# A change to a kernel

A Trainium2 kernel in raw Bass. Each change is traced through the code before it is run; then its result is given, and at the end why.

## The inputs

From the reference program:

~~~python
D_MODEL = 1024
BATCH = 1
SEQ = 256
DEPTH = 2
CHUNK = 64
N_META = 16
Q_BLOCK = 128
EPS = 1e-5
N_A_LAYERS = DEPTH // 2
N_B_LAYERS = DEPTH - N_A_LAYERS
DIFF_HEAD_DIM = 64
DIFF_HEADS = D_MODEL // (2 * DIFF_HEAD_DIM)
DIFF_V_DIM = 2 * DIFF_HEAD_DIM
ROPE_THETA = 500000.0
ROT_DIM = DIFF_HEAD_DIM // 4
MLA_HEADS = D_MODEL // 64
MLA_NOPE = 64
MLA_ROPE = 32
MLA_V = 64
Q_LORA = 3 * D_MODEL // 8
KV_LORA = D_MODEL // 4
MLA_ROPE_THETA = 10000.0
D_FF = 128 * ((8 * D_MODEL // 3 + 127) // 128)
CONV_W = 3
HEAD_DIM = 64
N_HEADS_A = D_MODEL // (2 * HEAD_DIM)
N_HEADS_B = D_MODEL // (2 * HEAD_DIM)
N_KV_B = N_HEADS_B // 4
N_HEADS_C = D_MODEL // HEAD_DIM
WINDOW_B = 128
DILATION_PAIRS = ((128, 1), (512, 4), (2048, 16))
BLOCK = 128
D_FF_2 = 4 * D_MODEL
EPS_2 = 1e-6
EVEN_IN_WIDTH = 3 * N_HEADS_A * HEAD_DIM + N_HEADS_B * HEAD_DIM + 2 * N_KV_B * HEAD_DIM
EVEN_MIX_WIDTH = (N_HEADS_A + N_HEADS_B) * HEAD_DIM
ODD_MIX_WIDTH = N_HEADS_C * HEAD_DIM
def setup_inputs(seed=0):
    out = dict(first_inputs(seed))
    for name, value in second_inputs(seed + 1).items():
        if name != "x":
            out[name + "_2"] = value
    return out
def setup_inputs(seed=0):
    import zlib
    import numpy as np
    out = dict(_drawn_inputs(seed))
    spreads = {}
    factors = {'a_sub_norm': 2.834,
     'kv_norm': 8.0,
     'kv_a_norm': 8.0,
     'b_attn_norm': 8.0,
     'b_q_a_norm': 8.0,
     'ffn_norm': 2.823,
     'ffn_conv_b': 8.0,
     'g_mix_2': 4.286,
     'a_q_gain_2': 8.0,
     'a_k_gain_2': 8.0,
     'b_q_gain_2': 8.0,
     'b_k_gain_2': 8.0,
     'c_q_gain_2': 8.0,
     'c_k_gain_2': 8.0,
     'b_sinks_2': 24.304}
    for name, (base, spread) in spreads.items():
        noise = np.random.default_rng([zlib.crc32(name.encode()), seed]).standard_normal(out[name].shape)
        drawn = base * np.exp(spread * noise) if base else spread * noise
        out[name] = __import__('jax').numpy.asarray(drawn.astype(out[name].dtype))
    for name, factor in factors.items():
        out[name] = (out[name] * factor).astype(out[name].dtype)
    return out
~~~

## The kernel

This version passes the check below. Parts that the changes do not touch are left out, as marked.

~~~python
from contextlib import ExitStack
import numpy as np
import concourse.bass as bass
from concourse import mybir
F32 = mybir.dt.float32
F32R = mybir.dt.float32r
ALU = mybir.AluOpType
ACT = mybir.ActivationFunctionType
AX = mybir.AxisListType
ds = bass.ds
P = 128
D = 1024
META = 16
SEQ = 256
T = META + SEQ
KC = D // P
# ... lines 17 to 43 left out
LINEARS = (
    ("a_in",     12, 1, 24,  8, 128,  256,    0, T,   "mix",   "A"),
# ... lines 46 to 78 left out
               + [(4, "v", m, 2, 512 * (m % 2)) for m in (4, 5, 0, 1, 2, 3)]
               + [(4 + g, k, g if k == "r" else 2 * g + m, kcs, at) for g in (1, 2, 3) for k, m, kcs, at in TWO_PAIRS])
LATENT_SIZES = (2048, 2048, 2048, 1664, 2048, 1664, 1664, 1664)
LIN_BANKS = {"a_in": ((0, 1, 2, 3, 5, 6), (0, 1)), "a_o": ((), (0, 1, 3, 4)),
             "e_in": ((0, 1, 6, 7), (0, 1)), "o_in": ((0, 1, 6, 3), (0, 1)),
             "b_in": ((0, 1, 2, 3, 4, 5) + (0, 1, 2) * 2, (0, 1)), "b_o": ((), (0, 1, 3, 4)),
# ... lines 85 to 91 stand in the diff
V_AT = (5, 6, 10, 12, 16, 18, 23, 25)
SUB_AT = (9, 11, 13, 17, 19, 21, 26, 28)
OUT_AT = (10, 12, 14, 18, 20, 22, 27, 29)
FIRST_AT = (0, 1, 6, 7)
PAIRS = 8
# ... lines 97 to 99 left out
def stages():
    made, sizes, turn, freed = {}, [], 0, {"A": 0, "D": 0, "G": HEAD}
    before = None
# ... lines 103 to 106 left out
        st.slot0, st.turn, st.before = len(sizes), turn, before
# ... lines 108 to 150 left out
def program(nc, tokens, weights, vecs, consts, even_bias, forget_w, out):
    ST, SIZES = stages()
    NSLOTS = len(SIZES)
    with ExitStack() as ctx:
        def sem(name):
            return ctx.enter_context(nc.semaphore(name))
        def sb(name, cols, dt=F32):
            return ctx.enter_context(nc.sbuf_tensor(name, [P, cols], dt))
# ... lines 159 to 182 left out
        both = sb("both", KC)
# ... lines 184 to 188 left out
        oA = overlay("A_", ("qk", 16 * T, F32), ("vT", 2 * T, F32), ("V", 2 * D, F32), ("Vm", D, F32), ("S", 4 * 416, F32),
# ... lines 190 to 195 left out
        oB = overlay("B_", ("k", 8 * T, F32), ("qn", 8 * T, F32), ("qr", 4 * T, F32), ("kr", T, F32), ("V", 2 * D, F32),
# ... lines 197 to 206 left out
        oE = overlay("E_", ("qk", 13 * SEQ, F32), ("V", 2 * 640, F32), *PAIR, ("bias", 16 * 384, F32), ("es", 16, F32), ("vT", SEQ, F32))
        oO = overlay("O_", ("qk", 16 * SEQ, F32), ("V", 2 * D, F32), *PAIR, ("fg", P, F32), ("fg_hi", P, F32R),
# ... lines 209 to 211 left out
        ps = ctx.enter_context(nc.psum_tensor("ps", [P, 8 * BANK], F32))
        def bank(b, lo=0, n=BANK, parts=slice(0, P)):
            return ps[parts, b * BANK + lo:b * BANK + lo + n]
        def c_(name, lo=0, n=None, parts=slice(0, P)):
            at = CST[name] + lo
# ... lines 217 to 233 left out
        mixed = sem("mixed")
# ... lines 235 to 272 left out
        x_rounded = sem("x_rounded")
# ... lines 274 to 287 left out
        x_rest = sem("x_rest")
# ... lines 289 to 305 left out
        freed = {"A": freedA, "D": freedD, "G": gated}
        def freed_by(st, turn):
# ... lines 308 to 310 left out
            if st.kind in ("mix", "latent"):
                by_d = turn in st.d_blocks
                e, n = "D" if by_d else "A", sum((s in st.d_blocks) == by_d for s in range(turn + 1))
# ... lines 314 to 335 left out
        def raw_x(x, gain, first, n, among=1, nth=0, of=None):
            p = Part()
            p.x, p.gain, p.first, p.n, p.among, p.nth = x, gain, first, n, among, nth
            if of is None:
                p.rounded, p.rest = take(x_rounded, KC * among), take(x_rest, KC * among)
            else:
                p.rounded, p.rest = of.rounded, of.rest
# ... lines 343 to 345 left out
        def split_x(chunks, x="x"):
            p = Part()
            p.x = x
            p.rounded, p.rest = take(x_rounded, chunks), take(x_rest, chunks)
# ... lines 350 to 354 left out
        def x_tile(p, which):
            return {"x": (x_hi, x_lo), "x2": (oX["x_hi"], oX["x_lo"])}[p.x][which]
        def heads(o, name, stage):
# ... lines 358 to 361 left out
            a.rdened, a.mixed, a.turned = take(rdened, PAIRS), take(mixed, PAIRS), take(turned, PAIRS)
# ... lines 363 to 365 left out
        def pairs(o, name, stage, vwidth):
# ... lines 367 to 369 left out
            a.end = MIX_AT[name][-1]
            a.scored, a.maxed, a.exped = take(scored, PAIRS), take(maxed, 4 * PAIRS), take(exped, 4 * PAIRS)
            a.rdened, a.mixed = take(rdened, PAIRS), take(mixed, PAIRS)
            a.pt_out, a.normed = take(pt_out, PAIRS), take(normed, PAIRS)
            if name == "B":
# ... lines 375 to 388 left out
        atA = heads(oA, "A", "a_in")
# ... lines 390 to 402 left out
        atB = pairs(oB, "B", "b_in", D)
# ... lines 404 to 412 left out
        atE = pairs(oE, "E", "e_in", 640)
        xE = split_x(KC, "x2")
# ... lines 415 to 418 left out
        atO = pairs(oO, "O", "o_in", D)
        xO = split_x(KC, "x2")
# ... lines 421 to 434 left out
        def unit_evicted(a, s):
            at = {0: (), 1: (0, 1)}.get(s, (s,))
            return [a.st.units.index(b) for b in at if b in a.st.units]
        def freed_d(st, s):
            return st.freed["D"] + st.d_blocks.index(s) + 1
        def unit_summed(a, s):
            later = range(2, 10) if a.name == "E" else (2,)
# ... lines 442 to 446 left out
        def q_of(a, n):
            return (8 + n if n < 4 else n - 4) if a.name == "E" else n
        def k_of(a, n):
            return (12 if n < 4 else n) if a.name == "E" else 8 + n
        def v_at(a, n, e):
            if a.name == "E":
                return 512 + 64 * e if n < 4 else 128 * (n - 4) + 64 * e
            return 128 * n + 64 * e
        def unit_of(a, block):
            return [qk_block(a, u) for u in range(a.n)].index(block)
        def v_blocks(a, n):
            at = v_at(a, n, 0)
            return max(i + 1 for i, q in enumerate([q for q in a.st.seq if q[1] == "v"])
                       if q[2] <= at < q[2] + a.st.width[q[0]])
        def pair_at(where, a, s):
            return [n for n, at in enumerate(where[a.name]) if at == s]
        def out_slot(k, c):
            return k // 4 * 2 + c // 4, (k % 4 * 4 + c % 4) * P
        def refills(st, s):
            out = []
            for j in range(st.slots):
                mine = [b for b, q in enumerate(st.seq) if q[0] == j]
                n = SIZES[st.slot0 + j + SPL]
                for half in range(2):
                    lo, hi = half * n // 2, (half + 1) * n // 2
                    users = [b for b in mine if lo < st.span[b][1] and hi > st.span[b][0]]
# ... lines 473 to 476 left out
        def from_x(p):
            return (lambda k, n: (x_tile(p, 0)[:, k * T:k * T + n], x_tile(p, 1)[:, k * T:k * T + n])), x_rest, \
                lambda k: p.rest + k + 1
        def from_raw(name):
            p = X[name]
            return (lambda k, n: (x_tile(p, 0)[:, k * T:k * T + n], x_tile(p, 1)[:, k * T:k * T + n])), x_rest, \
                lambda k: p.rest + raw_at(p, k)
# ... lines 484 to 486 left out
        src = {
# ... lines 488 to 493 left out
            "e_in": from_raw("mix0"), "e_o": from_x(xE),
# ... lines 495 to 497 left out
            "o_in": from_raw("mix1"), "f_o": from_x(xO),
        }
        SHUF = {"A": [(p + 8) % 16 if p < 16 else p for p in range(32)], "R": [(p + 16) % 32 for p in range(32)]}
        def freed_a(st, s):
            return st.freed["A"] + sum(b not in st.d_blocks for b in range(s + 1))
# ... lines 503 to 529 left out
        def _(sp):
            sp.dma_start(vec[:, 0:KC], vecs[:, 0:KC]).then_inc(gains_in, 16)
            def load(st, i, j):
# ... lines 533 to 539 left out
                if isinstance(i, int) and s == 0:
                    q = n // 4
                    sp.dma_start(raw[:, 0:2 * q], row[:, 0:2 * q]).then_inc(landed_first, 16)
                    for i, (lo, hi) in enumerate(((2, 4), (4, KC))):
                        sp.dma_start(h[:, lo * T:hi * T], tokens[:, lo * T:hi * T]).then_inc(tokens_in[i + 1], 16)
# ... lines 545 to 568 left out
        def _(pe):
            def passes(target, s, w_cols, xs, start, stop, parts=P):
                at = (s % SPL) * SLOT
                hi = w_hi[:, at + w_cols.start:at + w_cols.stop]
                lo = w_lo[:, at + w_cols.start:at + w_cols.stop]
                pe.matmul(target, hi, xs[0], start=start, stop=False)
                pe.matmul(target, hi, xs[1], start=False, stop=False)
                return pe.matmul(target, lo, xs[0], start=False, stop=stop)
            def slot(st, i, j, first):
# ... lines 578 to 591 left out
                for c, b in order:
# ... lines 593 to 615 left out
                    lo, n = 0, st.n
                    if st.kind == "gated" and b == 1 and st.layer == 1:
                        lo, n = META - st.first, SEQ
                    hi_x, lo_x = operand(kc, st.n)
                    xs = (hi_x[:, lo:lo + n], lo_x[:, lo:lo + n])
                    target = bank(bank_of(st, turn), 0, n, slice(0, st.mw))
                    w0 = c * st.width[j] + b * st.mw
                    mm = passes(target, s, slice(w0, w0 + st.mw), xs, kc == 0, kc == st.spg * st.kcs - 1)
                    if c == st.kcs - 1:
                        mm.then_inc(done, 1)
# ... lines 626 to 639 left out
            def mixed_part(st, s, c):
# ... lines 641 to 657 left out
                if kind == "qk":
                    mm = passes(bank(bank_of(st, s), 0, st.n), at, slice(w0, w1), x, c == 0, c == KC - 1)
                else:
# ... lines 661 to 664 left out
                    mm = pe.matmul(to, x[1], w_hi[:, at + w0:at + w1], start=False, stop=c == KC - 1)
                if c == KC - 1:
                    mm.then_inc(done, 1)
# ... lines 668 to 693 left out
            def latent_block(st, s, cs=None):
# ... lines 695 to 697 left out
                mm, last_half = None, None
                for c in range(kcs) if cs is None else cs:
# ... lines 700 to 722 left out
                    hi, lo = w_hi[:, at0 + w0:at0 + w0 + width], w_lo[:, at0 + w0:at0 + w0 + width]
                    if kind != "v":
                        mm = passes(to, slot_at, slice(w0, w0 + width), x, c == 0, c == kcs - 1)
# ... lines 726 to 735 left out
                    pe.matmul(to, x[0], lo, start=False, stop=False)
                    mm = pe.matmul(to, x[1], hi, start=False, stop=c == kcs - 1)
                if cs is None or kcs - 1 in cs:
                    mm.then_inc(done, 1)
            def latent_sum(b, blocks):
                pe.wait_ge(sq_made, blocks[-1] + 1)
                for m in blocks:
                    mm = pe.matmul(bank(b, 0, T), ones[:, :], oB["sq"][:, m * T:m * T + T], start=m == blocks[0], stop=m == blocks[-1])
                mm.then_inc(f_summed, 1)
# ... lines 745 to 756 left out
            def latent_scores(a, n):
# ... lines 758 to 771 left out
                for t, (col, nk) in enumerate(((0, 144), (144, T))):
# ... lines 773 to 777 left out
                    for e in range(2):
                        p, r = rope_rows_of(n, e), n // 2 * T
                        mm = pe.matmul(bank(3 + e, col, nk), oB["qr"][p, r + q0:r + q0 + P], oB["kr"][p, 0:nk],
                                       start=False, stop=True, tile_position=(p.start, 0))
                mm.then_inc(scored, 1)
            def latent_turn(a, n):
# ... lines 784 to 792 left out
                for e in range(2):
                    at = (n % 2 * 2 + e) * 416
                    for b, lo in enumerate((16, 160, 288)):
                        tr = pe.transpose(bank(5 + e, b * P, P), oB["S"][:, at + lo:at + lo + P], c_("ident", 0, P))
                tr.then_inc(turned, 1)
            def latent_mix(a, n):
# ... lines 799 to 804 left out
                if n:
                    pe.wait_ge(x_rest, xB.rest + n)
                vc = P * n
                for e in range(2):
                    at = 32 * (n // 2) + 4 * (n % 2) + 2 * e
                    pe.matmul(bank(7, 0, 2, slice(64 * e, 64 * e + 64)), oB["Vm"][0:META, vc + 64 * e:vc + 64 * e + 64],
                              oB["PTq"][0:META, at:at + 2], start=True, stop=True)
                for k, (lo, cols) in enumerate(((0, SEQ), (P, P))):
                    for e in range(2):
                        at = (n % 2 * 2 + e) * 384 + k * SEQ
                        pe.matmul(bank(7, 2 + lo, cols, slice(64 * e, 64 * e + 64)), oB["V"][:, k * D + vc + 64 * e:k * D + vc + 64 * e + 64],
                                  oB["PT"][:, at:at + cols], start=k == 0, stop=False)
                at = n % 2 * SEQ
                mm = pe.matmul(bank(7, 2, SEQ), oB["V3"][0:96, vc:vc + P], oB["PT3"][0:96, at:at + SEQ], start=False, stop=True)
                mm.then_inc(mixed, 1)
            def latent_steps(a, s):
                for n in pair_at(SCORES_AT, a, s):
                    latent_scores(a, n)
                for n in pair_at(TURN_AT, a, s):
                    latent_turn(a, n)
                for n in pair_at(MIX_AT, a, s):
# ... lines 826 to 841 left out
            def out_head(st, a, steps):
                pieces = [(b, c) for b in range(4) for c in range(4)] + [(b, c) for c in range(4, 8) for b in range(4)]
                for i, (b, c) in enumerate(pieces):
                    mm = out_part(st, a, b, c)
                    if a.name == "A" and (b, c) == (3, 3):
                        mm.then_inc(slot0_read, 1)
                    if i in PLACES[a.name]:
                        steps(PLACES[a.name].index(i))
                for half in range(2):
                    for b in range(4, 8):
                        for c in range(4 * half, 4 * half + 4):
                            mm = out_part(st, a, b, c)
                    if half == 0:
                        mm.then_inc(slot_read, 1)
            def out_part(st, a, k, c):
# ... lines 857 to 861 left out
                if c == 0:
# ... lines 863 to 865 left out
                    elif k < 4:
                        pe.wait_ge(maxed, a.maxed + 4 * PAIRS)
                        if a.name == "B":
                            pe.wait_ge(meta_scored, PAIRS)
                        if a.name == "A":
# ... lines 871 to 874 left out
                    pe.wait_ge(x_sem, x_at(c))
                mm = passes(bank(bank_of(st, k), 0, st.n), s, slice(w0, w0 + P), operand(c, st.n), c == 0, c == KC - 1)
                if c == KC - 1:
                    mm.then_inc(done, 1)
                return mm
# ... lines 880 to 889 stand in the diff
                if a.name == "E":
                    pe.wait_ge(second, 3)
                for t in range(2):
                    tr = pe.transpose(bank(2, 16 * t, 16), over_t[0:16, t * P:t * P + P],
                                      cst[0:16, CST["ident"]:CST["ident"] + 16])
                tr.then_inc(rcol_turned, 1)
            def head_sum(a, u):
# ... lines 897 to 902 left out
                if a.name == "E" and a.st.units[u] > 5:
# ... lines 904 to 914 left out
            def pair_scores(a, n):
# ... lines 916 to 918 left out
                elif a.name == "O":
                    pe.wait_ge(gate_d, 6)
                q, k = q_of(a, n) * SEQ, k_of(a, n) * SEQ
                for t, (col, nk) in enumerate(((0, P), (P, SEQ))):
                    for e in range(2):
                        p = slice(64 * e, 64 * e + 64)
                        mm = pe.matmul(bank(3 + e, col, nk), a.o["qk"][p, q + t * P:q + t * P + P], a.o["qk"][p, k:k + nk],
                                       start=True, stop=a.name == "E")
                    if a.name == "O":
                        for e in range(2):
                            p = slice(64 * e, 64 * e + 64)
                            mm = pe.matmul(bank(3 + e, col, nk), a.o["sel"][p, 2 * n + e:2 * n + e + 1].broadcast_to([64, P]),
                                           a.o["c2"][p, 0:nk], start=False, stop=True)
                mm.then_inc(scored, 1)
# ... lines 933 to 942 left out
                        tr = pe.transpose(bank(5 + e, b * P, P), a.o["S"][:, at + b * P:at + b * P + P], c_("ident", 0, P))
                    tr.then_inc(turned, 1)
            def pair_mix(a, n):
                pe.wait_ge(pt_out, a.pt_out + n + 1)
                pe.wait_ge(pt2_out, a.pt2_out + n + 1)
                if a.name == "E" and n < 4:
# ... lines 949 to 960 stand in the diff
                pe.wait_ge(ssq, n.ssq + n.chunks)
                if n.lned:
                    pe.wait_ge(lned, n.lned)
                pe.matmul(bank(4, 0, n.n), ones[:, :], acc[:, 0:n.n], start=True, stop=True).then_inc(summed, 1)
            def gain_sum():
                pe.wait_ge(finals, GAINED)
                pe.matmul(bank(5, 0, SEQ), ones[:, :], acc2[:, :], start=True, stop=True).then_inc(summed, 1)
            def forget_gate():
                pe.wait_ge(gate_d, 1)
                for c in range(KC):
                    x = src["o_in"][0](c, SEQ)
                    hi, lo = oO["fg_hi"][:, c * 16:c * 16 + 16], oO["fg_lo"][:, c * 16:c * 16 + 16]
# ... lines 973 to 975 left out
                    mm = pe.matmul(to, lo, x[0], start=False, stop=c == KC - 1)
                mm.then_inc(fg_done, 1)
# ... lines 978 to 992 left out
            def first_sums():
                for c in range(4):
                    pe.wait_ge(first_added, c // 2 + 1)
                    mm = pe.matmul(bank(4, 0, T), ones[:, :], oA["sq"][:, c * T:c * T + T], start=c == 0, stop=c == 3)
                mm.then_inc(summed, 1)
            def turn_first_rstd(a):
                pe.wait_ge(rstd_made, N["a_attn"].rstd + 1)
                pe.wait_ge(consts_first, 16)
                for i, (lo, n) in enumerate(((META, P), (META + P, P), (0, META))):
                    tr = pe.transpose(bank(7, 16 * i, 16, slice(0, n)), rstd[0:16, lo:lo + n], cst[0:16, CST["ident"]:CST["ident"] + 16])
                tr.then_inc(rcol_turned, 1)
            def head_scores(a, u):
# ... lines 1005 to 1015 left out
                for t, (col, nk) in enumerate(((0, 144), (144, T))):
                    for m in range(2):
                        p, q0 = slice(64 * m, 64 * m + 64), q + META + t * P
                        mm = pe.matmul(bank(3 + m, col, nk), oA["qk"][p, q0:q0 + P], oA["qk"][p, k:k + nk], start=True, stop=True)
                mm.then_inc(scored, 1)
# ... lines 1021 to 1033 left out
            def head_mix(a, u):
# ... lines 1035 to 1041 left out
                vc, pt, pm = u * P, u % 2 * 384, u % 2 * SEQ
                pe.matmul(bank(7, 0, META), oA["Vm"][0:META, vc:vc + P], oA["PTq"][0:META, 32 * u:32 * u + META], start=True, stop=True)
                pe.matmul(bank(7, META, SEQ), oA["V"][:, vc:vc + P], oA["PT"][:, pt:pt + SEQ], start=True, stop=False)
                pe.matmul(bank(7, META + P, P), oA["V"][:, D + vc:D + vc + P], oA["PT"][:, pt + SEQ:pt + 384], start=False, stop=False)
                pe.matmul(bank(7, META, SEQ), oA["V3"][0:80, vc:vc + P], oA["PT3"][0:80, pm:pm + SEQ], start=False, stop=True)\
                  .then_inc(mixed, 1)
# ... lines 1048 to 1053 left out
            def values_turn(a, u):
# ... lines 1055 to 1063 left out
                for col, lo, n in ((0, META, P), (P, META + P, P), (2 * P, 0, META)):
                    tr = pe.transpose(bank(2, col, P, slice(0, n)), oA["vT"][:, at + lo:at + lo + n], c_("ident", 0, P))
                tr.then_inc(v_turned, 1)
            def head_steps(a, s):
                for u in pair_at(SCORES_AT, a, s):
                    head_scores(a, u)
                for u in pair_at(TURN_AT, a, s):
                    head_turn(a, u)
                for u in pair_at(MIX_AT, a, s):
# ... lines 1073 to 1099 left out
            mixed_stage(ST["e_in"], atE, xE, ST["e_o"], N["final"])
            linear(ST["up0"])
            linear(ST["down0"])
            mixed_stage(ST["o_in"], atO, xO, ST["f_o"], N["mix1"])
# ... lines 1104 to 1106 left out
        def _(act):
# ... lines 1108 to 1114 left out
            def first_quarter(q):
                n = SIZES[0] // 4
                act.wait_ge(landed_first if q < 2 else landed[0], 16)
                act.activation(w_hi[:, q * n:(q + 1) * n], raw[:, q * n:(q + 1) * n], ACT.Copy).then_inc(hi_made if q % 2 else first_hi, 1)
            def part(s0, half, n=None):
# ... lines 1120 to 1122 left out
                act.activation(w_hi[:, to + a:to + b], raw[:, fr + a:fr + b], ACT.Copy).then_inc(hi_made, 1)
# ... lines 1124 to 1127 left out
            def slot(st, i, j):
# ... lines 1129 to 1162 left out
                if st.kind == "relu2":
                    for k in ks:
                        ge(act, gated, i, pb, st.gated + k + 1)
                        act.activation(oG["g_hi"][:, ds(i * (pb * SEQ) + k * SEQ, SEQ)], oG["gate"][:, (k % 2) * SEQ:(k % 2 + 1) * SEQ],
                                       ACT.Copy).then_inc(g_rounded, 1)
# ... lines 1168 to 1179 left out
            def gated_hi(st, i, j):
                n = T if st.layer == 0 else SEQ
                ge(act, gated, i, 4, st.gated + j + 1)
                act.activation(oF["g_hi"][:, ds(i * (4 * T) + j * T, n)], oF["gate"][:, (j % 2) * T:(j % 2) * T + n],
                               ACT.Copy).then_inc(g_rounded, 1)
            def raw_hi(p, st, i, k):
                ge(act, freedD, i, 2 * st.step, st.freed["D"] + (k + 1) * st.step)
                act.activation(x_tile(p, 0)[:, ds(i * (2 * T) + k * T, p.n)], h[:, ds(i * (2 * T) + k * T + p.first, p.n)],
                               ACT.Copy, scale=gain_of(p, i, k)).then_inc(x_rounded, 1)
# ... lines 1189 to 1197 left out
            def mixed_stage(st, a, x, n):
                for s in range(1, a.end + 1):
                    if s == 1:
                        norm_rstd(n)
                        if a.name == "O":
                            forget_weights()
                        refill(st, 0)
                        if a.name == "E":
                            second_rstd()
                    if s == 2 and a.name == "O":
                        turned_rstd(a)
                    if a.name == "O":
                        forget_step(s)
                    for u in unit_summed(a, s)[:1]:
# ... lines 1212 to 1217 stand in the diff
                        head_square(a, u)
                    if s == 1 and a.name == "E":
# ... lines 1220 to 1227 stand in the diff
                        act.wait_ge(bv_turned, 1)
                        act.activation(oE["V"][:, :].rearrange("p (t c) -> p t c", t=2)[:, :, 512:640],
                                       bank(2, 0, SEQ).rearrange("p (t c) -> p t c", t=2), ACT.Copy).then_inc(bv_out, 1)
                    if s == a.last + 2:
                        for half in range(2):
                            whole(st.slot0 + st.slots + 2, half)
                    if s <= a.last:
                        refill(st, s)
            def out_stage(st):
# ... lines 1237 to 1241 left out
                for k in range(8):
                    if k == 4:
                        act.wait_ge(slot_read, 1 + OUTS.index(st.name))
# ... lines 1245 to 1254 left out
            def latent_stage(st, a, x):
                for s in range(1, a.end + 1):
# ... lines 1257 to 1265 left out
                    if s == 10:
                        act.wait_ge(f_turned, 1)
                        for to, i, by in ((oB["rk"], 0, 1.0), (oB["rq"], 1, -(96 ** -0.5))):
                            act.activation(to[:, 0:3].unsqueeze(2), bank(6, 48 * i, 48).rearrange("p (t c) -> p t c", t=3)[:, :, 0:1],
                                           ACT.Copy, scale=by).then_inc(f_stored, 1)
                        act.activation(oB["rk"][0:32, 4:6].unsqueeze(2),
                                       bank(6, 96, 32, slice(0, 32)).rearrange("p (q c) -> p q c", q=2)[:, :, 0:1],
                                       ACT.Copy).then_inc(f_stored, 1)
                    if s <= a.last and st.seq[s][1] in "nrv" and s not in st.d_blocks:
                        latent_store(st, s)
                    for n in pair_at(TURN_AT, a, s):
                        latent_pt(a, n)
                    for n in pair_at(MIX_AT, a, s):
                        act.wait_ge(mixed, a.mixed + n + 1)
                        act.activation(xpair(n, T)[0][:, 0:2 + SEQ], bank(7, 0, 2 + SEQ), ACT.Copy).then_inc(x_rounded, 1)
                    for n in pair_at(EXP_AT, a, s):
# ... lines 1282 to 1287 left out
            def latent_split(st, s):
# ... lines 1289 to 1291 left out
                act.activation(c_tile(s)[0], src_ps, ACT.Copy, scale=c_gain(s)).then_inc(latent_hi, 1)
# ... lines 1293 to 1298 left out
            def latent_store(st, s):
# ... lines 1300 to 1302 left out
                if kind == "n":
                    act.activation(oB["qn"][:, m * T:m * T + T], bank(b, 0, T), ACT.Copy).then_inc(freedA, 1)
                if kind == "r":
                    if m:
                        act.wait_ge(q_roped, m)
                    act.activation(oB["tmp"][:, (m + 1) % 2 * T:((m + 1) % 2 + 1) * T], bank(b, 0, T), ACT.Copy).then_inc(freedA, 1)
                if kind == "v":
                    act.wait_ge(f_stored, 1)
                    t, at = m // 2, m % 2 * 512
                    if t < 2:
                        act.activation(oB["V"][:, t * D + at:t * D + at + 512], bank(b), ACT.Copy, scale=oB["rk"][:, t:t + 1])\
                           .then_inc(freedA, 1)
                    else:
                        act.wait_ge(f_stored, 3)
                        for q in range(2):
                            act.activation(heads_half(oB["Vm2"], at, q), heads_half(ps, b * BANK, q), ACT.Copy,
                                           scale=oB["rk"][0:32, 4 + q:5 + q]).then_inc(vm2_made, 1)
                        act.activation(oB["Vm"][0:META, at:at + 512], bank(b, 0, 512, slice(0, META)), ACT.Copy,
                                       scale=oB["rk"][0:META, 2:3]).then_inc(freedA, 1)
            def latent_pt(a, n):
                act.wait_ge(turned, a.turned + n + 1)
                if n >= 2:
                    act.wait_ge(mixed, a.mixed + n - 1)
                m = n % 2 * SEQ
                act.activation(oB["PT3"][0:32, m:m + SEQ], bank(2, 0, SEQ, slice(0, 32)), ACT.Copy).then_inc(ptm_hi, 1)
                for e in range(2):
                    at = (n % 2 * 2 + e) * 384
                    op = act.activation(oB["PT"][:, at:at + 384], bank(5 + e, 0, 384), ACT.Copy)
# ... lines 1331 to 1359 left out
            def forget_weights():
                act.wait_ge(fg_in, 16)
                act.activation(oO["fg_hi"][:, :], oO["fg"][:, :], ACT.Copy).then_inc(gate_a, 1)
                act.activation(oO["sel"][:, :], c_("sel", 0, 16), ACT.Copy).then_inc(gate_a, 1)
            def forget_step(s):
# ... lines 1365 to 1369 left out
                if s == 6:
                    act.wait_ge(summed_up, 1)
                    act.activation(oO["c2"][:, :], bank(7, 0, SEQ), ACT.Copy, scale=-8.0).then_inc(gate_a, 1)
            def turned_rstd(a):
                act.wait_ge(rcol_turned, a.rcol_turned + 1)
                act.activation(a.o["rcol"][:, 0:2].unsqueeze(2),
                               bank(2, 0, 32).rearrange("p (t c) -> p t c", t=2)[:, :, 0:1],
                               ACT.Copy).then_inc(rcol_made, 1)
# ... lines 1378 to 1395 left out
            def pair_v(a, s):
                j, _, lo, t = a.st.seq[s]
# ... lines 1398 to 1400 left out
                act.activation(a.o["V"][:, t * a.vwidth + lo:t * a.vwidth + lo + w], bank(bank_of(a.st, s), 0, w), ACT.Copy,
                               scale=a.o["rcol"][:, t:t + 1]).then_inc(freedA, 1)
            def pair_pt(a, n):
                act.wait_ge(turned, a.turned + 2 * n + 2)
                if n >= 2:
                    act.wait_ge(mixed, a.mixed + n - 1)
                at = (n % 2 * 2 + 1) * 384
                act.activation(a.o["PT"][:, at:at + 384], bank(6, 0, 384), ACT.Copy).then_inc(pt2_out, 1)
            def pair_probs(a, n):
# ... lines 1410 to 1412 left out
                        act.wait_ge(maxed, a.maxed + 4 * n + 2 * e + t + 1)
                        view = a.o["S"][:, at:at + nk]
                        act.activation(view, view, ACT.Exp, scale=-1.0, bias=nmax[:, k:k + 1],
                                       accum_out=den[:, k:k + 1]).then_inc(exped, 1)
                if a.name == "E" and n < 4:
                    act.wait_ge(sunk, n + 1)
                    es = oE["es"][:, 4 * n:4 * n + 4]
# ... lines 1420 to 1426 stand in the diff
                               bias=eps[:, n.eps:n.eps + 1]).then_inc(lned, 1)
                act.wait_ge(lned, n.lned + 1)
                act.activation(n.over[:, 0:n.n], ln_v[:, 0:n.n], ACT.Exp, scale=-0.5).then_inc(rstd_made, 1)
            def heads_stage(st, a, x):
                for s in range(a.end + 1):
                    if s == 2:
# ... lines 1433 to 1438 left out
                    if s == 3:
                        act.wait_ge(rcol_turned, a.rcol_turned + 1)
                        act.activation(oA["rcol"][:, 0:2].unsqueeze(2),
                                       bank(7, 0, 32).rearrange("p (t c) -> p t c", t=2)[:, :, 0:1], ACT.Copy)
                        act.activation(oA["rcol"][0:META, 2:3], bank(7, 32, 1, slice(0, META)), ACT.Copy).then_inc(rcol_made, 1)
# ... lines 1444 to 1447 left out
                    for u in pair_at(TURN_AT, a, s):
                        act.wait_ge(turned, a.turned + u + 1)
                        if u >= 2:
                            act.wait_ge(mixed, a.mixed + u - 1)
                        if u == 0:
                            act.wait_ge(gaps_clear, 1)
                        for to in (oA["PTm"][0:META], oA["PT3"][0:META], oA["PT3"][64:64 + META]):
                            act.activation(to[:, u % 2 * SEQ:u % 2 * SEQ + SEQ], bank(6, 0, SEQ, slice(0, META)), ACT.Copy).then_inc(pt3_out, 1)
                        act.activation(oA["PT"][:, u % 2 * 384:u % 2 * 384 + 384], bank(5, 0, 384), ACT.Copy).then_inc(pt_out, 1)
                    for u in pair_at(EXP_AT, a, s):
                        first_probs(a, u)
                    for u in pair_at(MIX_AT, a, s):
                        act.wait_ge(mixed, a.mixed + u + 1)
# ... lines 1461 to 1469 left out
                    for u in range(PAIRS):
                        if OUT_AT[u] == s:
                            act.wait_ge(y_made, u + 1)
                            act.activation(x_tile(x, 0)[:, u * T:u * T + T], oA["y"][:, u % 2 * T:u % 2 * T + T], ACT.Copy)\
                               .then_inc(x_rounded, 1)
# ... lines 1475 to 1478 left out
            def first_store(a, s):
# ... lines 1480 to 1489 left out
                act.activation(to, bank(bank_of(a.st, s), 0, T), ACT.Copy).then_inc(freedA, 1)
            def values_out(a, u):
# ... lines 1492 to 1495 left out
                for to in (oA["Vm"][0:META], oA["V3"][0:META], oA["V3"][32:32 + META]):
                    act.activation(to[:, u * P:u * P + P], bank(2, 2 * P, P, slice(0, META)), ACT.Copy,
                                   scale=oA["rcol"][0:META, 2:3]).then_inc(v3_out, 1)
                for t in range(2):
                    op = act.activation(oA["V"][:, t * D + u * P:t * D + u * P + P], bank(2, t * P, P), ACT.Copy,
# ... lines 1501 to 1529 left out
            for c in range(KC):
                if c in (0, 2, 4):
                    act.wait_ge(tokens_in[c // 2], 16)
                act.activation(x_hi[:, c * T:c * T + T], hcol(c, 0, T), ACT.Copy, scale=gain_of(p, 0, c)).then_inc(x_rounded, 1)
                if c in FIRST_AT:
                    first_quarter(FIRST_AT.index(c))
# ... lines 1536 to 1555 left out
            act.activation(heads_r[:, :], c_("heads", 0, P), ACT.Copy).then_inc(heads_made, 1)
            mixed_stage(ST["e_in"], atE, xE, N["final"])
# ... lines 1558 to 1561 left out
            mixed_stage(ST["o_in"], atO, xO, N["mix1"])
# ... lines 1563 to 1567 left out
        def _(dve):
# ... lines 1569 to 1642 left out
            def raw_lo(p, i, k):
                ge(dve, x_rounded, i, 2 * p.among, p.rounded + raw_at(p, k))
                cols = ds(i * (2 * T) + k * T, p.n)
                dve.scalar_tensor_tensor(x_tile(p, 1)[:, cols], h[:, ds(i * (2 * T) + k * T + p.first, p.n)], gain_of(p, i, k),
                                         x_tile(p, 0)[:, cols].bitcast(F32), ALU.mult, ALU.subtract).then_inc(x_rest, 1)
            def gated_a(st, i, j):
                lo = 2 if st.layer == 0 else 0
# ... lines 1650 to 1755 left out
            def latent_stage(st, a, x):
                for s in range(1, a.end + 1):
# ... lines 1758 to 1785 left out
                        dve.tensor_scalar(oB["V"][:, D + 512:2 * D], bank(bank_of(st, s)), oB["rk"][:, 1:2], None, ALU.mult)\
# ... lines 1787 to 1822 left out
                    for n in pair_at(TURN_AT, a, s):
                        dve.wait_ge(turned, a.turned + n + 1)
                        if n >= 2:
                            dve.wait_ge(mixed, a.mixed + n - 1)
# ... lines 1827 to 1831 left out
                    for n in pair_at(MIX_AT, a, s):
                        dve.wait_ge(x_rounded, x.rounded + n + 1)
                        hi, lo = xpair(n, T)
                        dve.tensor_tensor(lo[:, 0:2 + SEQ], bank(7, 0, 2 + SEQ), hi[:, 0:2 + SEQ].bitcast(F32), ALU.subtract).then_inc(x_rest, 1)
# ... lines 1836 to 1842 left out
            def latent_rest(st, s):
                hi, lo = c_tile(s)
# ... lines 1845 to 1869 left out
                        dve.tensor_tensor_reduce(oB["S"][:, at:at + nk], bank(3 + e, col, nk), c_("mask1", col, nk), -1.0, BIG,
                                                 ALU.add, ALU.min, nmax[:, k:k + 1]).then_inc(maxed, 1)
# ... lines 1872 to 1977 left out
            def head_scale(a, u):
# ... lines 1979 to 1981 left out
                dve.scalar_tensor_tensor(view, view, v_("e_qk" if a.name == "E" else "f_qk", m),
                                         a.o["nrs"][:, (u % 2) * SEQ:(u % 2 + 1) * SEQ], ALU.mult, ALU.mult).then_inc(qk_done, 1)
            def pair_maxima(a, n):
# ... lines 1985 to 1987 left out
                if a.name == "E" and n % 2 == 0:
                    dve.wait_ge(bias_in[n // 2], 16)
                for e in range(2):
                    for t, (col, nk) in enumerate(((0, P), (P, SEQ))):
                        at, k = (n % 2 * 2 + e) * 384 + col, 4 * n + 2 * t + e
                        if a.name == "E":
# ... lines 1994 to 1997 left out
                        if a.name == "E" and n < 4:
                            start = lam_t[:, 40 + n + 4 * e:41 + n + 4 * e]
                        dve.tensor_tensor_reduce(a.o["S"][:, at:at + nk], bank(3 + e, col, nk), table, -(64 ** -0.5), start,
                                                 ALU.add, ALU.min, nmax[:, k:k + 1]).then_inc(maxed, 1)
                if a.name == "E" and n < 4:
# ... lines 2003 to 2005 left out
            def pair_pt(a, n):
                dve.wait_ge(turned, a.turned + 2 * n + 1)
                if n >= 2:
                    dve.wait_ge(mixed, a.mixed + n - 1)
                at = n % 2 * 2 * 384
                dve.tensor_copy(a.o["PT"][:, at:at + 384], bank(5, 0, 384)).then_inc(pt_out, 1)
            def pair_norm(a, n):
                k = slice(4 * n, 4 * n + 4)
                dve.wait_ge(exped, a.exped + 4 * (n + 1))
                if a.name == "E" and n < 4:
# ... lines 2016 to 2018 left out
                dve.reciprocal(rden[:, k], den[:, k]).then_inc(rdened, 1)
                dve.wait_ge(rdened, a.rdened + n + 1)
                for e in range(2):
                    for t, (col, nk) in enumerate(((0, P), (P, SEQ))):
                        view = a.o["S"][:, (n % 2 * 2 + e) * 384 + col:(n % 2 * 2 + e) * 384 + col + nk]
                        op = dve.tensor_scalar(view, view, rden[:, 4 * n + 2 * t + e:4 * n + 2 * t + e + 1], None, ALU.mult)
# ... lines 2025 to 2031 stand in the diff
                dve.tensor_tensor(oG["rsq"][:, :], rstd[:, 0:SEQ], rstd[:, 0:SEQ], ALU.mult).then_inc(rsq_made, 1)
                dve.wait_ge(rsq_made, 1 if n is N["mlp0"] else 2)
            def heads_stage(st, a, x):
                for s in range(1, a.end + 2):
                    if s == 1:
# ... lines 2037 to 2049 left out
                    for u in pair_at(NORM_AT, a, s):
                        first_norm(a, u)
                    for u in range(PAIRS):
                        if OUT_AT[u] + 1 == s:
                            dve.wait_ge(x_rounded, x.rounded + u + 1)
                            dve.tensor_tensor(x_tile(x, 1)[:, u * T:u * T + T], oA["y"][:, u % 2 * T:u % 2 * T + T],
                                              x_tile(x, 0)[:, u * T:u * T + T].bitcast(F32), ALU.subtract).then_inc(x_rest, 1)
# ... lines 2057 to 2065 left out
                    for u in pair_at(SCORES_AT, a, s):
                        first_maxima(a, u)
                    if not (s in NORM_AT["A"] and s in [a_block(1, u) for u in range(1, PAIRS)]):
                        outputs(s)
            def outputs(s):
                for u in range(PAIRS):
                    if SUB_AT[u] == s:
                        dve.wait_ge(a_rsed, u + 1)
                        if u >= 2:
                            dve.wait_ge(x_rounded, xA.rounded + u - 1)
                        dve.scalar_tensor_tensor(oA["y"][:, u % 2 * T:u % 2 * T + T], bank(7, 0, T), lam[:, 6:7],
                                                 oA["rs"][:, u % 2 * T:u % 2 * T + T], ALU.mult, ALU.mult).then_inc(y_made, 1)
            def first_rope(a, u, s):
# ... lines 2079 to 2086 left out
                dve.stream_shuffle(shuf, tmp, SHUF["A"]).then_inc(a_rope, 1)
                dve.tensor_tensor(both_of(rot), both_of(tmp), table("cosr"), ALU.mult).then_inc(a_rope, 1)
                if s in NORM_AT["A"]:
# ... lines 2090 to 2104 left out
                        dve.tensor_tensor_reduce(oA["S"][:, at:at + nk], bank(3 + m, col, nk), c_("mask1", col, nk), -(64 ** -0.5), BIG,
                                                 ALU.add, ALU.min, nmax[:, k:k + 1]).then_inc(maxed, 1)
# ... lines 2107 to 2166 left out
            for c in range(KC):
# ... lines 2168 to 2170 left out
                if c in FIRST_AT:
                    first_quarter(FIRST_AT.index(c))
# ... lines 2173 to 2182 left out
            mixed_stage(ST["e_in"], atE, xE)
# ... lines 2184 to 2267 left out
def pack_weights(w):
    ST, SIZES = stages()
    packed = np.zeros((len(SIZES), P, SLOT), np.float32)
    for st in ST.values():
        m = w[st.name]
        for j in range(st.slots):
# ... lines 2274 to 2280 left out
            if st.kind == "mix":
# ... lines 2282 to 2285 left out
                else:
                    lo = w[st.name + "_v"][:, entry[1]:entry[1] + entry[2]]
# ... lines 2288 to 2291 left out
            lo = block * st.per * st.mw
# ... lines 2293 to 2344 left out
    both = lambda m: np.concatenate([m[:P, :P], m[P:]], axis=1)
# ... lines 2346 to 2412 left out
~~~

## The check

Each version is built for the chip and then run in the instruction-level simulator with its race detector on. The run must end, and the outputs must be finite and agree with the reference within bounds. A version can fail by a data race, a semaphore race, a deadlock, NaN or inf, wrong values, a read of memory that it has not written, or a refusal by the build. The simulator fills memory that was never written with NaN and refuses most reads of bytes that still belong to an earlier tile. The race detector takes semaphore waits and drains, with what follows from them, as order. Queue order serves between TensorE's matmuls and transposes, except in the row-tile case below; on another engine it does not order a compute instruction's write after an earlier compute instruction's read, whatever the distance. It also counts as data races, when nothing orders them, two engines on one PSUM bank and 32-partition quadrant, reads included; two matmuls from different row tiles of one tiling mode into one bank and quadrant; and two Pool instructions in which different Q7 cores both read or both write the same 16 partitions, the cores being counted from each operand's start partition. A wait on an engine's compute instruction covers its earlier compute instructions. Most reads of SBUF or PSUM bytes last written under another tensor's name are refused, padding included.

## Change 1, to the kernel above

~~~diff
--- before.py
+++ after.py
@@ -85,7 +85,7 @@
              "e_o": ((), (0, 1, 3, 4)), "f_o": ((), (0, 1, 3, 4))}
 SCORES_AT = {"A": (5, 7, 9, 13, 15, 17, 21, 23), "B": (12, 14, 21, 23, 26, 28, 31, 32), "E": (5, 7, 9, 10, 12, 14, 16, 17), "O": (7, 9, 11, 13, 15, 19, 21, 23)}
 TURN_AT = {"A": (7, 9, 11, 15, 17, 19, 23, 26), "B": (15, 19, 24, 27, 29, 31, 33, 35), "E": (7, 9, 11, 12, 14, 16, 18, 19), "O": (9, 11, 13, 15, 17, 21, 24, 25)}
-MIX_AT = {"A": (8, 10, 12, 16, 18, 20, 25, 27), "B": (19, 21, 27, 29, 32, 33, 35, 36), "E": (9, 11, 13, 14, 16, 18, 19, 20), "O": (11, 13, 15, 17, 19, 23, 25, 26)}
+MIX_AT = {"A": (8, 10, 12, 16, 18, 20, 25, 27), "B": (19, 21, 27, 29, 32, 33, 35, 36), "E": (11, 11, 14, 14, 18, 18, 19, 20), "O": (13, 13, 17, 17, 23, 23, 25, 26)}
 EXP_AT = {"A": (6, 8, 10, 14, 16, 18, 22, 24), "B": (13, 16, 22, 24, 27, 29, 31, 32)}
 NORM_AT = {"A": (7, 9, 11, 15, 17, 19, 23, 25), "B": (14, 17, 22, 25, 28, 30, 32, 33)}
 PLACES = {"A": (3, 7, 11, 15, 19, 23, 27), "B": (3, 7, 11, 15, 19, 23, 27), "E": (7, 15, 21), "O": (7, 15, 21)}
@@ -880,10 +880,10 @@
             def pair_steps(a, s):
                 for n in pair_at(SCORES_AT, a, s):
                     pair_scores(a, n)
+                for n in pair_at(MIX_AT, a, s):
+                    pair_mix(a, n)
                 for n in pair_at(TURN_AT, a, s):
                     pair_turn(a, n)
-                for n in pair_at(MIX_AT, a, s):
-                    pair_mix(a, n)
             def turn_rstd(a):
                 over_t = over(a.st.name)
                 pe.wait_ge(rstd_made, N[SCALED_BY[a.st.name]].rstd + 1)
@@ -949,12 +949,12 @@
                     pe.wait_ge(bv_out, 1)
                 else:
                     pe.wait_ge(freedA, a.st.freed["A"] + v_blocks(a, n))
-                if n:
-                    pe.wait_ge(x_rest, (xE if a.name == "E" else xO).rest + n)
+                if n >= 2:
+                    pe.wait_ge(x_rest, (xE if a.name == "E" else xO).rest + n - 1)
                 for k, (lo, cols) in enumerate(((0, SEQ), (P, P))):
                     for e in range(2):
                         at, vc = (n % 2 * 2 + e) * 384 + k * SEQ, k * a.vwidth + v_at(a, n, e)
-                        mm = pe.matmul(bank(7, lo, cols, slice(64 * e, 64 * e + 64)), a.o["V"][:, vc:vc + 64],
+                        mm = pe.matmul(bank(7, n % 2 * SEQ + lo, cols, slice(64 * e, 64 * e + 64)), a.o["V"][:, vc:vc + 64],
                                        a.o["PT"][:, at:at + cols], start=k == 0, stop=k == 1)
                 mm.then_inc(mixed, 1)
             def norm_sum(n):
@@ -1212,6 +1212,8 @@
                         head_rstd(a, u)
                     if s <= a.last and st.seq[s][1] == "v":
                         pair_v(a, s)
+                    for k in pair_at(MIX_AT, a, s):
+                        pair_hi(a, x, k)
                     for k in pair_at(TURN_AT, a, s):
                         pair_pt(a, k)
                     for u in unit_evicted(a, s) if s <= a.last else []:
@@ -1220,8 +1222,6 @@
                         turned_rstd(a)
                     for u in unit_summed(a, s)[1:]:
                         head_rstd(a, u)
-                    for k in pair_at(MIX_AT, a, s):
-                        pair_hi(a, x, k)
                     for k in pair_at(SCORES_AT, a, s):
                         pair_probs(a, k)
                     if a.name == "E" and s == 6:
@@ -1420,7 +1420,7 @@
                     act.activation(es, es, ACT.Exp).then_inc(es_made, 1)
             def pair_hi(a, x, n):
                 act.wait_ge(mixed, a.mixed + n + 1)
-                act.activation(x_tile(x, 0)[:, n * T:n * T + SEQ], bank(7, 0, SEQ), ACT.Copy).then_inc(x_rounded, 1)
+                act.activation(x_tile(x, 0)[:, n * T:n * T + SEQ], bank(7, n % 2 * SEQ, SEQ), ACT.Copy).then_inc(x_rounded, 1)
             def norm_rstd(n):
                 act.wait_ge(summed, n.summed + 1)
                 act.activation(ln_v[:, 0:n.n], bank(4, 0, n.n), ACT.Ln, scale=1.0 / n.dim,
@@ -2025,7 +2025,7 @@
                 op.then_inc(normed, 1)
             def pair_lo(a, x, n):
                 dve.wait_ge(x_rounded, x.rounded + n + 1)
-                dve.tensor_tensor(x_tile(x, 1)[:, n * T:n * T + SEQ], bank(7, 0, SEQ),
+                dve.tensor_tensor(x_tile(x, 1)[:, n * T:n * T + SEQ], bank(7, n % 2 * SEQ, SEQ),
                                   x_tile(x, 0)[:, n * T:n * T + SEQ].bitcast(F32), ALU.subtract).then_inc(x_rest, 1)
             def mlp_scale(n):
                 dve.wait_ge(rstd_made, n.rstd + 1)
~~~

### Trace

1. The diff, hunk by hunk.
- `MIX_AT`: "E" becomes (11, 11, 14, 14, 18, 18, 19, 20) and "O" becomes (13, 13, 17, 17, 23, 23, 25, 26). Pairs 0/1, 2/3 and 4/5 now mix in the same step. The last entries, which give `a.end`, are unchanged.
- `pair_steps` on TensorE: `pair_mix` now comes before `pair_turn`.
- `pair_mix`: the wait on `x_rest` drops from `rest + n` to `rest + n - 1`, for n >= 2 only. The target moves to bank 7, column `n % 2 * SEQ + lo`.
- ScalarE `mixed_stage`, two hunks: `pair_hi` moves up, ahead of `pair_pt`.
- `pair_hi` reads `bank(7, n % 2 * SEQ, SEQ)`.
- `pair_lo` on VectorE reads the same columns.

2. Do the new columns fit? SEQ = 256. Even n writes columns 0..255 (k = 0) and 128..255 (k = 1). Odd n writes 256..511 and 384..511. A bank holds 512 fp32 values, so both halves lie inside bank 7. The matmuls write partitions `64 * e` to `64 * e + 64`, e = 0 and 1, so each mix covers all four quadrants. `pair_hi` and `pair_lo` read all 128 partitions. Each read half is written by mix n before `act.wait_ge(mixed, a.mixed + n + 1)` passes.

3. Do the written-bits survive two groups in one bank? TensorE runs mix 0's four matmuls, then mix 1's. Mix 1's `start=k == 0` clears the bits of the whole bank after mix 0's group has finished, and clears bits, not data. Columns 0..255 keep their values.

4. What kept the engines apart on bank 7 before? Mix n waited for `x_rest >= rest + n`, which is `pair_lo(n - 1)` complete. That in turn waited `x_rounded >= x.rounded + n`, which is `pair_hi(n - 1)` complete. The chain was mix 0, hi 0, lo 0, mix 1, with one engine on the bank at a time.

5. Stage E, step 11, after the change. `pair_at(MIX_AT, a, 11)` gives [0, 1].
- TensorE mix 0 waits for `pt_out` +1, `pt2_out` +1 and `bv_out`, writes columns 0..255, and raises `mixed` to +1.
- Mix 1 waits for `pt_out` +2, `pt2_out` +2 and `bv_out`. With n = 1, `if n >= 2` skips the `x_rest` wait.
- ScalarE `pair_hi(0)` waits only for `mixed` +1, then reads columns 0..255.

6. Does anything order `pair_hi(0)` against mix 1's writes to columns 256..511? ScalarE issues `pair_hi(0)` in its step 11. Mix 1's `pt2_out` +2 comes from ScalarE `pair_pt(1)`, at step `TURN_AT["E"][1]` = 9, earlier than `pair_hi(0)`, so it does not cover it. `bv_out` comes from step 6. VectorE's `pair_pt(1)` waits for `turned` and, with n < 2, for nothing else. In the other direction `pair_hi(0)` does not wait for `mixed` +2. ScalarE's printed earlier waits cannot imply it either: `pair_pt(2)` now follows `pair_hi`. The Trainium skill, page "PSUM — Partial Sum Buffer", states that two engines on one bank and quadrant collide even at disjoint columns. TensorE's write and ScalarE's read of bank 7 are therefore unordered and conflict.

7. Further pairs of the same kind. `pair_lo(0)` waits `x_rounded` +1, so it follows hi 0, but nothing ties it to `pair_hi(1)`, which waits only `mixed` +2. That is a VectorE read against a ScalarE read of bank 7. At step 14, mix 2 waits `rest + 1` (lo 0 only). Mix 3 waits `rest + 2` and overlaps hi 2. At the end, mix 7 (step 20) waits `rest + 6`, which is lo 5, leaving hi 6 and lo 6 open. Stage O repeats this at steps 13, 17 and 23.

8. Could a deadlock come first? At E step 11 TensorE runs mixes 0 and 1 and then turn 2. Both mixes need only turns 0 and 1 (steps 7 and 9). ScalarE `pair_pt(2)` needs `mixed` +1, already raised. At step 12 `pair_pt(3)` needs `mixed` +2, raised at step 11. At step 14 mixes 2 and 3 precede turn 4, whose `pair_pt(4)` needs `mixed` +3. At step 18 mixes 4 and 5 use turns 14 and 16; mix 6 at 19 uses turn 18, and mix 7 at 20 uses turn 19. No cycle appears in the printed lines. VectorE's `mixed_stage` order and the waits of `pair_turn` are left out.

9. Weighing. Columns, operands and accumulation are sound, and the printed waits form no cycle up to step 11. The first fault is the one in step 6: mix 1's matmuls into bank 7 against `pair_hi(0)`'s read, lacking any semaphore order on every schedule. The pairs in step 7 follow it. The forecast is a PSUM bank conflict reported as a data race.

Verdict before the run: it fails with a data race (chance of passing: 4 in 100).

### Result

The version failed with a data race.

~~~text
PsumBankConflict: PSUM bank conflict (core 0): Activation READ(ps) and the earlier PE WRITE(ps) both use PSUM bank 7, partitions 0-31, and nothing orders them: the earlier instruction is PE instruction #5213 and engine Activation is only synchronized with PE instructions through #5210.
Prior Instruction I-5408 :  PE Matmult out=[dt.float32@ps_set+3968:[[4096, 64], [1, 128]]] in=[dt.float32@E_PT_set+1024:[[1536, 128], [1, 128]], dt.float32@E_V_set+1152:[[1280, 128], [1, 64]]] start_tensor_calc=False stop_tensor_calc=True tile_size=(128, 64) tile_position=(0, 0) 
Current Instruction I-11464 : ACT Activation wait:S[mixed]>=17 out=[dt.float32r@X_x_hi_set:[[2176, 128], [1, 256]]] in=[dt.float32@ps_set+3584:[[4096, 128], [1, 256]], 0, 1, 0] func=ActivationFunctionType.Copy  update:S[x_rounded]++1
~~~

## Trying a fix

Step 6 found this fault: the Activation READ behind `mixed` >= 17 is `pair_hi(0)`, covered by PE #5210, while PE #5213, mix 1's matmul at `ps_set+3968`, shares bank 7. The repair must separate the engines by couple, including step 7's pairs, and keep pairs 6 and 7 serial.

~~~diff
--- before.py
+++ after.py
@@ -950,6 +950,6 @@
                 else:
                     pe.wait_ge(freedA, a.st.freed["A"] + v_blocks(a, n))
-                if n >= 2:
-                    pe.wait_ge(x_rest, (xE if a.name == "E" else xO).rest + n - 1)
+                if n == 7 or n and n % 2 == 0:
+                    pe.wait_ge(x_rest, (xE if a.name == "E" else xO).rest + n)
                 for k, (lo, cols) in enumerate(((0, SEQ), (P, P))):
                     for e in range(2):
@@ -1420,5 +1420,5 @@
                     act.activation(es, es, ACT.Exp).then_inc(es_made, 1)
             def pair_hi(a, x, n):
-                act.wait_ge(mixed, a.mixed + n + 1)
+                act.wait_ge(mixed, a.mixed + (n | 1 if n < 6 else n) + 1)
                 act.activation(x_tile(x, 0)[:, n * T:n * T + SEQ], bank(7, n % 2 * SEQ, SEQ), ACT.Copy).then_inc(x_rounded, 1)
             def norm_rstd(n):
@@ -2025,5 +2025,5 @@
                 op.then_inc(normed, 1)
             def pair_lo(a, x, n):
-                dve.wait_ge(x_rounded, x.rounded + n + 1)
+                dve.wait_ge(x_rounded, x.rounded + (n | 1 if n < 6 else n) + 1)
                 dve.tensor_tensor(x_tile(x, 1)[:, n * T:n * T + SEQ], bank(7, n % 2 * SEQ, SEQ),
                                   x_tile(x, 0)[:, n * T:n * T + SEQ].bitcast(F32), ALU.subtract).then_inc(x_rest, 1)
~~~

Bank 7 now passes from both mixes to both `pair_hi` reads, then both `pair_lo` reads, then the next couple. Pairs 6 and 7, mixed in different steps, pass it singly, which avoids `pair_hi(6)` waiting for a mix that needs a later `pair_pt(7)`. No mix waits inside a couple for VectorE, whose `pair_pt` likely precedes `pair_lo`. The left-out VectorE order is the remaining deadlock risk, judged small. Chance of passing: 88 in 100.

The patched version passed the check.

The run confirms that the three changed waits together leave no reported conflict and no deadlock; no wait was tested alone, and the patched version was not run on a chip. It cures the fault and keeps the paired mixes, giving up the overlap of a couple's first `pair_hi` with its second mix. "No mix waits inside a couple for VectorE" is false: mix 1 waits for `pt_out` +2. VectorE's order was guessed, as "likely".

## Why change 1 failed

The rule that decides the case is that two engines on one PSUM bank and quadrant need an order, even at disjoint columns. The check's message names such a pair: mix 1's matmul writes from `ps_set+3968`, `pair_hi(0)` reads 256 columns from `ps_set+3584`, and nothing orders them. In the kernel before the change, `pe.wait_ge(x_rest, ... .rest + n)` held mix 1 until `pair_lo(0)`, and so `pair_hi(0)`, had finished; `if n >= 2` removed that.

A chip would be harmed if the accesses overlap in time (not run): the Trainium skill, page "PSUM — Partial Sum Buffer", reports a collision error and mostly wrong reads.

The trace in hindsight. Step 6 decided it. One claim of step 7 is false: hi 6 is not left open against mix 7, because mix 7 waits for `pt2_out` +8 from ScalarE's `pair_pt(7)`, which in step 19 now follows `pair_hi(6)` in the same queue (stage O is alike in step 25). Step 6's claim that no earlier ScalarE wait implies `mixed` +2 covered only printed lines; the message settles it. Step 8 rested on left-out lines, VectorE's `mixed_stage` and the waits of `pair_turn`; the run shows that no deadlock came before the conflict, and the patched version, with its own waits, ran to the end. The other pairs of step 7 were not reported, since the failing run stopped at the first fault; those with `pair_lo` also rest on VectorE's left-out order, in which a wait for `turned` or a raise of `pt_out` could order some of them.

To carry over. When two results are packed into halves of one PSUM bank and a wait is loosened by one trip, check each TensorE write, ScalarE read and VectorE read against the other half's accesses, because order is needed per bank and quadrant, not per column range.
